# A change to a kernel

A Trainium2 kernel in Tile. Each change is traced through the code before it is run; then its result is given, and at the end why.

## The inputs

From the reference program:

~~~python
D_MODEL = 1024
BATCH = 1
SEQ = 1024
DEPTH = 1
HEAD_DIM = 64
N_Q_HEADS = 8
N_KV_HEADS = 2
WINDOW = 128
ATT_BLOCK = 128
N_BUCKETS = 32
MAX_DISTANCE = 128
REC_HEADS = 4
REC_KEY_DIM = 128
REC_VAL_DIM = 128
REC_CHUNK = 64
D_FF = 2816
PLE_DIM = 256
EPS = 1e-6
ATT_Q_W = N_Q_HEADS * HEAD_DIM
ATT_KV_W = N_KV_HEADS * HEAD_DIM
REC_K_W = REC_HEADS * REC_KEY_DIM
REC_V_W = REC_HEADS * REC_VAL_DIM
IN_W = ATT_Q_W + 2 * ATT_KV_W + 2 * REC_K_W + 2 * REC_V_W + 2 * D_MODEL
kernel_name = "hybrid_swa_hgrn2_macaron_block"
_drawn_inputs = setup_inputs
def setup_inputs(seed: int = 0) -> dict:
    key = jax.random.key(seed)
    ks = jax.random.split(key, 24)
    f32 = jnp.float32
    def nrm(k, shape, scale):
        return jax.random.normal(k, shape, f32) * scale
    def gain(k, shape):
        return 1.0 + 0.05 * jax.random.normal(k, shape, f32)
    return {
        "x": nrm(ks[0], (BATCH, SEQ, D_MODEL), 1.0),
        "p": nrm(ks[1], (DEPTH, BATCH, SEQ, PLE_DIM), 1.0),
        "rel_bias": nrm(ks[2], (N_BUCKETS, N_Q_HEADS), 0.5),
        "lb_param": nrm(ks[3], (DEPTH + 1, REC_K_W), 1.0),
        "norm_ffn1": gain(ks[4], (DEPTH, D_MODEL)),
        "w_ffn1_in": nrm(ks[5], (DEPTH, D_MODEL, 2 * D_FF), D_MODEL ** -0.5),
        "w_ffn1_out": nrm(ks[6], (DEPTH, D_FF, D_MODEL), D_FF ** -0.5),
        "norm_mix": gain(ks[7], (DEPTH, D_MODEL)),
        "w_in": nrm(ks[8], (DEPTH, D_MODEL, IN_W), D_MODEL ** -0.5),
        "attn_sinks": nrm(ks[9], (DEPTH, N_Q_HEADS), 1.0),
        "rec_norm": gain(ks[10], (DEPTH, REC_VAL_DIM)),
        "w_att_proj": nrm(ks[11], (DEPTH, ATT_Q_W, D_MODEL), ATT_Q_W ** -0.5),
        "w_rec_proj": nrm(ks[12], (DEPTH, REC_V_W, D_MODEL), REC_V_W ** -0.5),
        "w_out": nrm(ks[13], (DEPTH, D_MODEL, D_MODEL), D_MODEL ** -0.5),
        "norm_ffn2": gain(ks[14], (DEPTH, D_MODEL)),
        "w_ffn2_in": nrm(ks[15], (DEPTH, D_MODEL, 2 * D_FF), D_MODEL ** -0.5),
        "w_ffn2_out": nrm(ks[16], (DEPTH, D_FF, D_MODEL), D_FF ** -0.5),
        "norm_ple": gain(ks[17], (DEPTH, D_MODEL)),
        "w_ple_gate": nrm(ks[18], (DEPTH, D_MODEL, D_MODEL), D_MODEL ** -0.5),
        "w_ple_proj": nrm(ks[19], (DEPTH, PLE_DIM, D_MODEL), PLE_DIM ** -0.5),
        "norm_final": gain(ks[20], (D_MODEL,)),
    }
def setup_inputs(seed=0):
    import zlib
    import numpy as np
    out = dict(_drawn_inputs(seed))
    spreads = {}
    factors = {'norm_ffn1': 2.678,
     'attn_sinks': 8.0,
     'rec_norm': 3.9,
     'norm_ffn2': 3.284,
     'norm_ple': 54.312,
     'rel_bias': 3.733}
    for name, (base, spread) in spreads.items():
        noise = np.random.default_rng([zlib.crc32(name.encode()), seed]).standard_normal(out[name].shape)
        drawn = base * np.exp(spread * noise) if base else spread * noise
        out[name] = __import__('jax').numpy.asarray(drawn.astype(out[name].dtype))
    for name, factor in factors.items():
        out[name] = (out[name] * factor).astype(out[name].dtype)
    return out
~~~

## The kernel

This version passes the check below.

~~~python
from contextlib import ExitStack
import concourse.bass as bass
import concourse.tile as tile
from concourse import bass_utils, mybir
from concourse._compat import with_exitstack
F32 = mybir.dt.float32
F32R = mybir.dt.float32r
I32 = mybir.dt.int32
AF = mybir.ActivationFunctionType
ALU = mybir.AluOpType
AX = mybir.AxisListType
P = 128
T = 1024
HB = 512
D = 1024
DC = D // P
DFF = 2816
FC = DFF // P
PLE = 256
EPS = 1e-6
NEG = -1e30
ATT_SCALE = 64 ** -0.5
C_AQ, C_AK, C_AV, C_RQ, C_RF, C_RI, C_RG, C_GA, C_GB = 0, 512, 640, 768, 1280, 1792, 2304, 2816, 3840
NB = T // P
HALVES = (slice(0, HB), slice(HB, T))
R_FFN1, R_MIX, R_FFN2, R_PLE, R_FINAL, R_LB0, R_LB1, R_REC = 0, 8, 16, 24, 32, 40, 44, 48
N_ROWS = 49
@with_exitstack
def kernel_body(ctx: ExitStack, tc: tile.TileContext, x, p, rel_bias, lb_param, norm_ffn1, w_ffn1_in,
                      w_ffn1_out, norm_mix, w_in, attn_sinks, rec_norm, w_att_proj, w_rec_proj, w_out,
                      norm_ffn2, w_ffn2_in, w_ffn2_out, norm_ple, w_ple_gate, w_ple_proj, norm_final,
                      c_ident, c_onehot, c_negrow, c_levels, out):
    nc = tc.nc
    const = ctx.enter_context(tc.tile_pool(name="const", bufs=1))
    blk_pool = ctx.enter_context(tc.tile_pool(name="blk", bufs=38))
    stage = ctx.enter_context(tc.tile_pool(name="stage", bufs=3))
    scr_pool = ctx.enter_context(tc.tile_pool(name="scr", bufs=5))
    small = ctx.enter_context(tc.tile_pool(name="small", bufs=3))
    psum = ctx.enter_context(tc.tile_pool(name="psum", bufs=8, space=bass.MemoryType.PSUM))
    dram = ctx.enter_context(tc.tile_pool(name="dram", bufs=1, space=bass.MemoryType.DRAM))
    def blk(dt=F32, name="blk"):
        return blk_pool.tile([P, T], dt, name=name, tag="blk")
    def scr(name="scr"):
        return scr_pool.tile([P, HB], F32, name=name, tag="scr")
    def bank():
        return psum.tile([P, HB], F32, name="ps", tag="ps")
    def f32(t):
        return t.bitcast(F32)
    ident = const.tile([P, P], F32, name="ident")
    nc.sync.dma_start(ident, c_ident)
    levels = const.tile([P, 7 * 64], I32, name="levels")
    ones = const.tile([P, 1], F32, name="ones")
    nc.vector.memset(ones, 1.0)
    def split(src, dt_hi, dt_lo, hi_eng=None, lo_eng=None):
        (hi_eng or nc.scalar.copy)(dt_hi, src)
        (lo_eng or nc.vector).tensor_sub(dt_lo, src, f32(dt_hi))
    def load_w(src, kc):
        raw = stage.tile([P, kc * P], F32, name="wraw", tag="wraw")
        if callable(src):
            src(raw)
        else:
            nc.sync.dma_start(raw.rearrange("p (k c) -> p k c", c=P), src)
        hi = stage.tile([P, kc * P], F32R, name="whi", tag="whi")
        lo = stage.tile([P, kc * P], F32R, name="wlo", tag="wlo")
        split(raw, hi, lo)
        return hi, lo
    def passes(w, k, xhi, xlo):
        wh = w[0][:, k * P:(k + 1) * P]
        wl = w[1][:, k * P:(k + 1) * P]
        return (wh, xhi[k]), (wh, xlo[k]), (wl, xhi[k])
    side = []
    def side_step():
        if side:
            side[0][0] -= 1
            if side[0][0] == 0:
                side.pop(0)[1]()
    def gemm_steps(w, kc, xhi, xlo, ps):
        for k in range(kc):
            for n, (wk, xk) in enumerate(passes(w, k, xhi, xlo)):
                for b in range(2):
                    nc.tensor.matmul(ps[b], wk, xk[:, HALVES[b]], start=(k == 0 and n == 0),
                                     stop=(k == kc - 1 and n == 2))
            side_step()
            yield
    def gemm(src, kc, xhi, xlo):
        w = load_w(src, kc)
        ps = [bank(), bank()]
        for _ in gemm_steps(w, kc, xhi, xlo, ps):
            pass
        return ps
    def cols(w, c, n=P, k0=0, kc=DC):
        return w[k0 * P:(k0 + kc) * P, c:c + n].rearrange("(k p) c -> p k c", p=P)
    def stats(acc, n_feat, nt=NB):
        ps = bank()
        for t in range(nt):
            nc.tensor.matmul(ps[:, t:t + 1], acc[:, t * P:(t + 1) * P], ones, start=True, stop=True)
        v = small.tile([P, nt], F32, name="st_v", tag="st_v")
        nc.vector.tensor_scalar(v, ps[:, 0:nt], 1.0 / n_feat, EPS, ALU.mult, ALU.add)
        s = small.tile([P, nt], F32, name="st_s", tag="st_s")
        nc.scalar.activation(s, v, AF.Sqrt)
        r = small.tile([P, nt], F32, name="st_r", tag="st_r")
        nc.vector.reciprocal(r, s)
        for _ in range(1):
            r2 = small.tile([P, nt], F32, name="st_r2", tag="st_r2")
            nc.vector.tensor_mul(r2, r, r)
            nc.vector.tensor_mul(r2, r2, v)
            nc.vector.tensor_scalar(r2, r2, -0.5, 1.5, ALU.mult, ALU.add)
            rn = small.tile([P, nt], F32, name="st_r", tag="st_r")
            nc.vector.tensor_mul(rn, r, r2)
            r = rn
        return r
    def bcast(r, name):
        rb = blk(name=name)
        for b in range(2):
            ps = bank()
            for t in range(4):
                nc.tensor.transpose(ps[:, t * P:(t + 1) * P], r[:, 4 * b + t:4 * b + t + 1].to_broadcast([P, P]),
                                    ident)
            nc.scalar.copy(rb[:, HALVES[b]], ps)
        return rb
    R = {}
    def stats_later(acc, name):
        def first():
            R["r"] = stats(acc, D)
        def second():
            R["rstd"] = bcast(R["r"], "rstd")
        side.extend([[4, first], [3, second]])
    def add_square(acc, h, c):
        if c == 0:
            nc.scalar.activation(acc, h, AF.Square)
        else:
            for sl in HALVES:
                sq = scr("sq")
                nc.scalar.activation(sq, h[:, sl], AF.Square)
                nc.gpsimd.tensor_add(acc[:, sl], acc[:, sl], sq)
    def prep(h, gcol, name):
        hi = blk(F32R, name + "h")
        lo = blk(F32R, name + "l")
        for sl in HALVES:
            nc.scalar.activation(hi[:, sl], h[:, sl], AF.Copy, scale=gcol)
            nc.vector.scalar_tensor_tensor(lo[:, sl], h[:, sl], gcol, f32(hi)[:, sl], ALU.mult, ALU.subtract)
        return hi, lo
    rows = const.tile([64, P], F32, name="rows")
    nc.sync.dma_start(rows[R_FFN1:R_FFN1 + DC, :], norm_ffn1.rearrange("o (c q) -> (o c) q", q=P))
    xcol = []
    for c in range(DC):
        r = blk(name="xcol")
        for b in range(2):
            nc.sync.dma_start(r[:, HALVES[b]].rearrange("p (t q) -> p t q", q=P),
                              x[0, HALVES[b], c * P:(c + 1) * P].rearrange("(t p) q -> p t q", p=P))
        xcol.append(r)
    for r0, src in ((R_MIX, norm_mix), (R_FFN2, norm_ffn2), (R_PLE, norm_ple)):
        nc.scalar.dma_start(rows[r0:r0 + DC, :], src.rearrange("o (c q) -> (o c) q", q=P))
    nc.scalar.dma_start(rows[R_FINAL:R_FINAL + DC, :], norm_final.rearrange("(c q) -> c q", q=P))
    nc.scalar.dma_start(rows[R_LB0:R_LB0 + 8, :], lb_param.rearrange("l (c q) -> (l c) q", q=P))
    nc.scalar.dma_start(rows[R_REC:R_REC + 1, :], rec_norm)
    pcol = const.tile([P, N_ROWS], F32, name="pcol")
    def gain(r, c):
        return pcol[:, r + c:r + c + 1]
    ps = bank()
    nc.tensor.transpose(ps[:, 0:DC], rows[0:DC, :], ident[0:DC, 0:DC])
    nc.vector.tensor_copy(pcol[:, 0:DC], ps[:, 0:DC])
    hT = []
    acc = blk(name="acc")
    xg = []
    for c in range(DC):
        h = blk(name="hT")
        hi = blk(F32R, "xgh")
        lo = blk(F32R, "xgl")
        for b, sl in enumerate(HALVES):
            ps = bank()
            for t in range(4):
                nc.tensor.transpose(ps[:, t * P:(t + 1) * P], xcol[c][:, (4 * b + t) * P:(4 * b + t + 1) * P], ident)
            nc.scalar.activation(hi[:, sl], ps, AF.Copy, scale=gain(R_FFN1, c))
            nc.vector.scalar_tensor_tensor(lo[:, sl], ps, gain(R_FFN1, c), f32(hi)[:, sl], ALU.mult, ALU.subtract)
            (nc.vector.tensor_copy if b else nc.scalar.copy)(h[:, sl], ps)
        hT.append(h)
        xg.append((hi, lo))
    def first_stats():
        for c in range(DC):
            add_square(acc, hT[c], c)
    def first_acc():
        R["r"] = stats(acc, D)
    def first_rstd():
        R["rstd"] = bcast(R["r"], "rstd")
    side.extend([[6, first_stats], [9, first_acc], [1, first_rstd]])
    def small_params():
        ps = bank()
        nc.tensor.transpose(ps[:, 0:N_ROWS], rows[0:N_ROWS, :], ident[0:N_ROWS, 0:N_ROWS])
        nc.vector.tensor_copy(pcol[:, DC:], ps[:, DC:N_ROWS])
    sinks = const.tile([P, 8], F32, name="sinks")
    lb = const.tile([P, 4], F32, name="lb")
    lb1 = const.tile([P, 4], F32, name="lb1")
    reld = dram.tile([8, P * 384], F32, name="reld")
    def parameters():
        small_params()
        nc.scalar.dma_start(levels, c_levels)
        rel_t = const.tile([32, 8], F32, name="rel_t")
        nc.scalar.dma_start(rel_t, rel_bias)
        onehot = blk(name="onehot")
        nc.scalar.dma_start(onehot[0:32, 0:384], c_onehot)
        nc.scalar.dma_start(onehot[0:8, 384:768], c_negrow)
        nc.scalar.dma_start(sinks, attn_sinks.to_broadcast([P, 8]))
        ps = bank()
        nc.tensor.matmul(ps[0:8, 0:384], rel_t, onehot[0:32, 0:384], start=True, stop=True)
        relrow = small.tile([8, 384], F32, name="relrow", bufs=1)
        nc.vector.tensor_add(relrow, ps[0:8, 0:384], onehot[0:8, 384:768])
        nc.scalar.dma_start(reld.rearrange("h (r k) -> h r k", k=384),
                            relrow.rearrange("h (o k) -> h o k", o=1).to_broadcast([8, P, 384]))
        lbm = small.tile([P, 4], F32, name="lbm", bufs=1)
        nc.vector.tensor_max(lbm, pcol[:, R_LB0:R_LB0 + 4], pcol[:, R_LB1:R_LB1 + 4])
        lbe = small.tile([P, 2, 4], F32, name="lbe", bufs=1)
        for j, r in enumerate((R_LB0, R_LB1)):
            nc.vector.tensor_sub(lbe[:, j, :], pcol[:, r:r + 4], lbm)
        nc.scalar.activation(lbe, lbe, AF.Exp)
        lbs = small.tile([P, 4], F32, name="lbs", bufs=1)
        nc.vector.tensor_add(lbs, lbe[:, 0, :], lbe[:, 1, :])
        nc.vector.reciprocal(lbs, lbs)
        nc.vector.tensor_mul(lb, lbe[:, 0, :], lbs)
        nc.vector.tensor_scalar(lb1, lb, -1.0, 1.0, ALU.mult, ALU.add)
    side.append([20, parameters])
    GROUPS = (6, 6, 5, 5)
    def swiglu(hT, xg, w_up, w_down, next_row, after):
        xhi = [a for a, _ in xg]
        xlo = [a for _, a in xg]
        f0 = 0
        nxt = []
        acc = None
        for gi, gn in enumerate(GROUPS):
            ghi, glo = [], []
            for f in range(f0, f0 + gn):
                wg = load_w(cols(w_up, f * P), DC)
                wu = load_w(cols(w_up, DFF + f * P), DC)
                pg, pu = [bank(), bank()], [bank(), bank()]
                sg = gemm_steps(wg, DC, xhi, xlo, pg)
                su = gemm_steps(wu, DC, xhi, xlo, pu)
                if f == 0:
                    for _ in zip(sg, su):
                        pass
                for _ in sg:
                    pass
                for _ in su:
                    pass
                gh, gl = blk(F32R, "gh"), blk(F32R, "gl")
                for b, sl in enumerate(HALVES):
                    a = scr("a")
                    nc.vector.tensor_mul(a, pg[b], R["rstd"][:, sl])
                    nc.scalar.activation(a, a, AF.Silu)
                    u = scr("u")
                    nc.vector.tensor_mul(u, pu[b], R["rstd"][:, sl])
                    nc.gpsimd.tensor_mul(a, a, u)
                    nc.scalar.copy(gh[:, sl], a)
                    nc.vector.tensor_sub(gl[:, sl], a, f32(gh)[:, sl])
                ghi.append(gh)
                glo.append(gl)
            last = gi == len(GROUPS) - 1
            for c in range(DC):
                ps = gemm(cols(w_down, c * P, P, f0, gn), gn, ghi, glo)
                for b, sl in enumerate(HALVES):
                    nc.vector.scalar_tensor_tensor(hT[c][:, sl], ps[b], 0.5, hT[c][:, sl], ALU.mult, ALU.add)
                if last:
                    if acc is None:
                        acc = blk(name="acc")
                    nxt.append(prep(hT[c], gain(next_row, c), "xg"))
                    add_square(acc, hT[c], c)
                    after(c)
            f0 += gn
        return nxt, acc
    hspill = dram.tile([DC, P, T], F32, name="hspill")
    def spill(c):
        nc.sync.dma_start(hspill[c], hT[c])
    xg, acc = swiglu(hT, xg, w_ffn1_in[0], w_ffn1_out[0], R_MIX, spill)
    stats_later(acc, "mix")
    W = w_in[0]
    xhi = [a for a, _ in xg]
    xlo = [a for _, a in xg]
    tasks = {}
    queue = []
    def proj_task(src, name):
        w = load_w(src, DC)
        ps = [bank(), bank()]
        yield from gemm_steps(w, DC, xhi, xlo, ps)
        o = blk(name=name)
        for b, sl in enumerate(HALVES):
            nc.vector.tensor_mul(o[:, sl], ps[b], R["rstd"][:, sl])
        tasks[name] = o
    def gate_task(j, c):
        w = load_w(cols(W, (C_GA, C_GB)[j] + c * P), DC)
        ps = [bank(), bank()]
        yield from gemm_steps(w, DC, xhi, xlo, ps)
        for b, sl in enumerate(HALVES):
            o = scr("gl")
            nc.vector.tensor_mul(o, ps[b], R["rstd"][:, sl])
            nc.sync.dma_start(gspill[j, c, :, sl], o)
    def pump(n):
        while n and queue:
            try:
                next(queue[0])
                n -= 1
            except StopIteration:
                queue.pop(0)
    def need(name):
        while name not in tasks:
            pump(1)
        return tasks.pop(name)
    def to_tok(src, name):
        o = blk(name=name)
        for b in range(2):
            ps = bank()
            for t in range(4):
                c = 4 * b + t
                nc.tensor.transpose(ps[:, t * P:(t + 1) * P], src[:, c * P:(c + 1) * P], ident)
            nc.scalar.copy(o[:, HALVES[b]], ps)
        return o
    def load_aq(i):
        def load(raw):
            rv = raw.rearrange("p (k j c) -> p k j c", j=2, c=64)
            for j in range(2):
                nc.sync.dma_start(rv[:, :, j, :], cols(W, C_AQ + (4 * j + i) * 64, 64))
        return load
    gspill = dram.tile([2, DC, P, T], F32, name="gspill")
    gates = [gate_task(j, c) for c in range(DC) for j in range(2)]
    def head_tasks(hh):
        return [proj_task(cols(W, c0 + hh * P), f"{n}{hh}")
                for n, c0 in (("ri", C_RI), ("rf", C_RF), ("rq", C_RQ), ("rg", C_RG))]
    queue += [proj_task(cols(W, C_AV), "av"), proj_task(load_aq(0), "aq0"), proj_task(cols(W, C_AK), "ak")]
    queue += [proj_task(load_aq(i), f"aq{i}") for i in range(1, 4)]
    queue += head_tasks(0) + gates[:6]
    for hh in range(1, 4):
        queue += head_tasks(hh)
    queue += gates[6:]
    bias = [blk(name="bias") for _ in range(2)]
    for j in range(2):
        src = bass.AP(reld.tensor, reld.offset + j * 4 * P * 384 + 127, [[383, P], [P * 384, 4], [1, 256]])
        nc.scalar.dma_start(bias[j].rearrange("p (h k) -> p h k", k=256), src)
    avT = need("av")
    aq = {0: need("aq0")}
    av = to_tok(avT, "av")
    ak = need("ak")
    def attention(i, u, q, dst):
        n0 = 2 * u
        s = blk(name="s")
        sv = s.rearrange("p (j n k) -> p j n k", j=2, n=2)
        for j in range(2):
            ps = bank()
            rows_ = slice(64 * j, 64 * j + 64)
            for m in range(2):
                n = n0 + m
                k0 = max(n - 1, 0) * P
                k1 = (n + 1) * P
                off = m * 256 + 256 - (k1 - k0)
                nc.tensor.matmul(ps[:, off:(m + 1) * 256], q[rows_, n * P:(n + 1) * P], ak[rows_, k0:k1],
                                 start=True, stop=True)
            bj = bias[j][:, i * 256:(i + 1) * 256]
            pv = ps.rearrange("p (n k) -> p n k", n=2)
            if n0 == 0:
                nc.vector.memset(sv[:, j, 0, 0:P], NEG)
                nc.vector.scalar_tensor_tensor(sv[:, j, 0, P:], pv[:, 0, P:], ATT_SCALE, bj[:, P:],
                                               ALU.mult, ALU.add)
                nc.vector.scalar_tensor_tensor(sv[:, j, 1, :], pv[:, 1, :], ATT_SCALE, bj, ALU.mult, ALU.add)
            else:
                nc.vector.scalar_tensor_tensor(
                    sv[:, j], pv, ATT_SCALE, bj.rearrange("p (o k) -> p o k", o=1).to_broadcast([P, 2, 256]),
                    ALU.mult, ALU.add)
        sink = sinks[:, i:i + 5:4].rearrange("p (j o) -> p j o", o=1).to_broadcast([P, 2, 2])
        m4 = small.tile([P, 2, 2], F32, name="m4", tag="m4")
        nc.vector.tensor_reduce(m4, sv, AX.X, ALU.max)
        nc.vector.tensor_max(m4, m4, sink)
        d4 = small.tile([P, 2, 2], F32, name="d4", tag="d4")
        nc.vector.tensor_sub(d4, sink, m4)
        nm4 = small.tile([P, 2, 2], F32, name="nm4", tag="nm4")
        nc.vector.tensor_scalar_mul(nm4, m4, -1.0)
        den = small.tile([P, 2, 2], F32, name="den", tag="den")
        for j in range(2):
            for m in range(2):
                nc.scalar.activation(sv[:, j, m, :], sv[:, j, m, :], AF.Exp, bias=nm4[:, j, m:m + 1],
                                     accum_out=den[:, j, m:m + 1])
        nc.scalar.activation(d4, d4, AF.Exp)
        nc.vector.tensor_add(den, den, d4)
        nc.vector.reciprocal(den, den)
        nc.vector.tensor_tensor(
            out=s.rearrange("p (a k) -> p a k", k=256), in0=s.rearrange("p (a k) -> p a k", k=256),
            in1=den.rearrange("p j (n o) -> p (j n) o", o=1).to_broadcast([P, 4, 256]), op=ALU.mult)
        yield
        sts = []
        for j in range(2):
            pt = bank()
            for a in range(4):
                if n0 == 0 and a == 0:
                    continue
                nc.tensor.transpose(pt[:, a * P:(a + 1) * P], s[:, (4 * j + a) * P:(4 * j + a + 1) * P], ident)
            a0 = P if n0 == 0 else 0
            st = scr("pT")
            nc.scalar.copy(st[:, a0:], pt[:, a0:])
            sts.append(st)
        yield
        po = bank()
        for j in range(2):
            st = sts[j]
            for m in range(2):
                n = n0 + m
                ks = [kb for kb in range(2) if n - 1 + kb >= 0]
                for kb in ks:
                    nc.tensor.matmul(po[64 * j:64 * j + 64, m * P:(m + 1) * P],
                                     av[:, (n - 1 + kb) * P + 64 * j:(n - 1 + kb) * P + 64 * j + 64],
                                     st[:, (2 * m + kb) * P:(2 * m + kb + 1) * P],
                                     start=(kb == ks[0]), stop=(kb == 1))
        nc.scalar.copy(dst[:, n0 * P:(n0 + 2) * P], po[:, 0:2 * P])
    def split_blk(src, name):
        hi, lo = blk(F32R, name + "h"), blk(F32R, name + "l")
        for sl in HALVES:
            split(src[:, sl], hi[:, sl], lo[:, sl])
        return hi, lo
    atts = []
    units = []
    outs = []
    for step in range(16 + 2):
        if step < 16:
            i, u = divmod(step, 4)
            if u == 0:
                q = aq.pop(0) if i == 0 else need(f"aq{i}")
                o = blk(name="att")
                outs.append(o)
            units.append(attention(i, u, q, o))
            next(units[step])
            pump(2)
        if 1 <= step <= 16:
            next(units[step - 1])
            pump(2)
        if step >= 2:
            next(units[step - 2], None)
            pump(2)
            if step % 4 == 1:
                atts.append(split_blk(outs[(step - 2) // 4], "as"))
    def pairs(ap, b):
        v = ap.rearrange("p (n x b) -> p n x b", x=2, b=b)
        return v[:, :, 0, :], v[:, :, 1, :]
    def hgrn(hh):
        vT = need(f"ri{hh}")
        f = need(f"rf{hh}")
        q = need(f"rq{hh}")
        rg = need(f"rg{hh}")
        k = blk(name="rk")
        for sl in HALVES:
            nc.scalar.activation(f[:, sl], f[:, sl], AF.Sigmoid)
            nc.vector.tensor_scalar(f[:, sl], f[:, sl], lb1[:, hh:hh + 1], lb[:, hh:hh + 1], ALU.mult, ALU.add)
            nc.vector.tensor_scalar(k[:, sl], f[:, sl], -1.0, 1.0, ALU.mult, ALU.add)
        nc.scalar.activation(rg, rg, AF.Sigmoid)
        yield
        vtok = to_tok(vT, "ri")
        yield
        at = blk(name="at")
        for b in range(2):
            ps = bank()
            for t in range(4):
                cs = slice((4 * b + t) * P, (4 * b + t + 1) * P)
                nc.tensor.matmul(ps[:, t * P:(t + 1) * P], k[:, cs], q[:, cs], start=True, stop=True)
            nc.vector.tensor_tensor(
                out=at[:, HALVES[b]].rearrange("p (c t) -> p c t", t=P), in0=ps.rearrange("p (c t) -> p c t", t=P),
                in1=ident.rearrange("p (o t) -> p o t", o=1).to_broadcast([P, 4, P]), op=ALU.mult)
        yield
        nc.gpsimd.tensor_mul(q, q, f)
        yield
        qs, ks, fl = q, k, f
        for lv in range(7):
            b = 1 << lv
            nb = 64 // b
            ps = bank()
            qu = qs.rearrange("p (c n x b) -> p c n x b", c=NB, x=2, b=b)[:, :, :, 1, :]
            for c in range(NB):
                nc.tensor.matmul(ps[:, c * 64:(c + 1) * 64], ks[:, c * P:(c + 1) * P], qu[:, c],
                                 start=True, stop=True)
            nc.vector.copy_predicated(
                at.rearrange("p (c n x b) -> p c n x b", c=NB, x=2, b=b)[:, :, :, 1, :],
                levels[:, lv * 64:(lv + 1) * 64].rearrange("p (o n b) -> p o n b", o=1, b=b)
                .to_broadcast([P, NB, nb, b]),
                ps.rearrange("p (c n b) -> p c n b", c=NB, b=b))
            n = T // b // 2
            fv = fl[:, 0:2 * n].rearrange("p (n x) -> p n x", x=2)
            fL, fU = fv[:, :, 0:1], fv[:, :, 1:2]
            kl, _ = pairs(ks, b)
            _, qu2 = pairs(qs, b)
            nc.gpsimd.tensor_tensor(out=qu2, in0=qu2, in1=fL.to_broadcast([P, n, b]), op=ALU.mult)
            nc.vector.tensor_tensor(out=kl, in0=kl, in1=fU.to_broadcast([P, n, b]), op=ALU.mult)
            fn = scr("F")
            nc.vector.tensor_tensor(out=fn[:, 0:n].rearrange("p (n x) -> p n x", x=1), in0=fL, in1=fU, op=ALU.mult)
            fl = fn
            yield
        kt = to_tok(ks, "kst")
        yield
        S = blk(name="S")
        dps = [bank(), bank()]
        for c in range(NB - 1):
            cs = slice(c * P, (c + 1) * P)
            d = dps[c // 4][:, (c % 4) * P:(c % 4 + 1) * P]
            nc.tensor.matmul(d, kt[:, cs], vtok[:, cs], start=True, stop=True)
            nx = S[:, (c + 1) * P:(c + 2) * P]
            if c == 0:
                nc.vector.tensor_copy(nx, d)
            else:
                nc.vector.scalar_tensor_tensor(nx, S[:, cs], fl[:, c:c + 1], d, ALU.mult, ALU.add)
        yield
        yield
        o = blk(name="rec")
        for b in range(2):
            ps = bank()
            for t in range(4):
                c = 4 * b + t
                cs = slice(c * P, (c + 1) * P)
                nc.tensor.matmul(ps[:, t * P:(t + 1) * P], vtok[:, cs], at[:, cs], start=True, stop=(c == 0))
                if c:
                    nc.tensor.matmul(ps[:, t * P:(t + 1) * P], S[:, cs], qs[:, cs], start=False, stop=True)
            nc.scalar.copy(o[:, HALVES[b]], ps)
        sq = blk(name="rsq")
        nc.scalar.activation(sq, o, AF.Square)
        yield
        r = stats(sq, P)
        yield
        rr = bcast(r, "rrstd")
        nc.gpsimd.tensor_mul(rg, rg, rr)
        nc.vector.scalar_tensor_tensor(o, o, gain(R_REC, 0), rg, ALU.mult, ALU.mult)
        recs.append(o)
    recs = []
    for hh in range(4):
        for _ in hgrn(hh):
            pump(2)
    recs = [split_blk(a, "rs") for a in recs]
    while queue:
        pump(1)
    def load_att_proj(c):
        def load(raw):
            for j in range(2):
                nc.sync.dma_start(
                    raw[64 * j:64 * j + 64, :].rearrange("p (k c) -> p k c", c=P),
                    w_att_proj[0, 256 * j:256 * j + 256, c * P:(c + 1) * P].rearrange("(k p) c -> p k c", p=64))
        return load
    def load_gates(c):
        g = []
        for j in range(2):
            t = blk(name="gate")
            nc.sync.dma_start(t, gspill[j, c])
            nc.scalar.activation(t, t, AF.Sigmoid)
            g.append(t)
        return g
    ms = []
    gts = {0: load_gates(0)}
    for c in range(DC):
        if c + 1 < DC:
            gts[c + 1] = load_gates(c + 1)
        ga, gb = gts.pop(c)
        pa = gemm(load_att_proj(c), 4, [a for a, _ in atts], [a for _, a in atts])
        pb = gemm(cols(w_rec_proj[0], c * P, P, 0, 4), 4, [a for a, _ in recs], [a for _, a in recs])
        mh, ml = blk(F32R, "mh"), blk(F32R, "ml")
        for b, sl in enumerate(HALVES):
            nc.vector.tensor_mul(ga[:, sl], pa[b], ga[:, sl])
            nc.vector.tensor_mul(gb[:, sl], pb[b], gb[:, sl])
            nc.gpsimd.tensor_add(ga[:, sl], ga[:, sl], gb[:, sl])
            split(ga[:, sl], mh[:, sl], ml[:, sl])
        ms.append((mh, ml))
    acc = blk(name="acc")
    xg = []
    for c in range(DC):
        h = blk(name="hT")
        nc.sync.dma_start(h, hspill[c])
        ps = gemm(cols(w_out[0], c * P), DC, [a for a, _ in ms], [a for _, a in ms])
        for b, sl in enumerate(HALVES):
            nc.vector.tensor_add(h[:, sl], ps[b], h[:, sl])
        xg.append(prep(h, gain(R_FFN2, c), "xg"))
        add_square(acc, h, c)
        nc.sync.dma_start(hspill[c], h)
    stats_later(acc, "f2")
    hT = []
    for c in range(DC):
        h = blk(name="hT")
        nc.sync.dma_start(h, hspill[c])
        hT.append(h)
    xg, acc = swiglu(hT, xg, w_ffn2_in[0], w_ffn2_out[0], R_PLE, lambda c: None)
    stats_later(acc, "ple")
    prow = [blk(name="prow") for _ in range(2)]
    for c in range(2):
        nc.sync.dma_start(prow[c].rearrange("p (t q) -> p t q", q=P),
                          p[0, 0, :, c * P:(c + 1) * P].rearrange("(t p) q -> p t q", p=P))
    pt = []
    orow = {}
    def embed():
        for j in range(2):
            ph, pl = blk(F32R, "ph"), blk(F32R, "pl")
            for b, sl in enumerate(HALVES):
                ps = bank()
                for t in range(4):
                    nc.tensor.transpose(ps[:, t * P:(t + 1) * P],
                                        prow[j][:, (4 * b + t) * P:(4 * b + t + 1) * P], ident)
                split(ps, ph[:, sl], pl[:, sl])
            pt.append((ph, pl))
    def product(src, kc, xs, sl):
        w = load_w(src, kc)
        ps = bank()[:, 0:sl.stop - sl.start]
        for k in range(kc):
            for n, (wk, xk) in enumerate(passes(w, k, [a for a, _ in xs], [a for _, a in xs])):
                nc.tensor.matmul(ps, wk, xk[:, sl], start=(k == 0 and n == 0), stop=(k == kc - 1 and n == 2))
            side_step()
        return ps
    def turn(c, t0, n, hg):
        ps = bank()
        for t in range(n):
            nc.tensor.transpose(ps[:, t * P:(t + 1) * P], hg[:, t * P:(t + 1) * P], ident)
            (nc.scalar.copy if t % 2 else nc.vector.tensor_copy)(
                orow[t0 + t][:, c * P:(c + 1) * P], ps[:, t * P:(t + 1) * P])
    def final(t0, n, acc):
        r = stats(acc, D, n)
        for t in range(n):
            o = orow.pop(t0 + t)
            if t % 2:
                nc.scalar.activation(o, o, AF.Copy, scale=r[:, t:t + 1])
            else:
                nc.vector.tensor_scalar_mul(o, o, r[:, t:t + 1])
            nc.sync.dma_start(out[0, (t0 + t) * P:(t0 + t + 1) * P, :], o)
    turns, finals = [], []
    for g0, gn in ((0, 4), (4, 2), (6, 2)):
        sl = slice(g0 * P, (g0 + gn) * P)
        width = gn * P
        acc = scr_pool.tile([P, HB], F32, name="facc", tag="facc", bufs=2)[:, 0:width]
        for c in range(DC):
            pg = product(cols(w_ple_gate[0], c * P), DC, xg, sl)
            if not pt:
                embed()
            if turns:
                turn(*turns.pop(0))
            if c == 1 and finals:
                final(*finals.pop(0))
            if c == 0:
                for t in range(gn):
                    orow[g0 + t] = blk(name="orow")
            pp = product(cols(w_ple_proj[0], c * P, P, 0, 2), 2, pt, sl)
            h = hT[c][:, sl]
            g = scr("g")[:, 0:width]
            nc.vector.tensor_mul(g, pg, R["rstd"][:, sl])
            nc.scalar.activation(g, g, AF.Sigmoid)
            nc.vector.tensor_mul(g, pp, g)
            nc.vector.tensor_add(h, h, g)
            hg = scr("hg")[:, 0:width]
            nc.gpsimd.tensor_scalar_mul(hg, h, gain(R_FINAL, c))
            if c == 0:
                nc.scalar.activation(acc, h, AF.Square)
            else:
                sq = scr("sq")[:, 0:width]
                nc.scalar.activation(sq, h, AF.Square)
                nc.vector.tensor_add(acc, acc, sq)
            turns.append((c, g0, gn, hg))
        finals.append((g0, gn, acc))
    turn(*turns.pop(0))
    final(*finals.pop(0))
_INS = ['x', 'p', 'rel_bias', 'lb_param', 'norm_ffn1', 'w_ffn1_in', 'w_ffn1_out', 'norm_mix', 'w_in',
        'attn_sinks', 'rec_norm', 'w_att_proj', 'w_rec_proj', 'w_out', 'norm_ffn2', 'w_ffn2_in', 'w_ffn2_out',
        'norm_ple', 'w_ple_gate', 'w_ple_proj', 'norm_final']
def _constants():
    import numpy as np
    ident = np.eye(P, dtype=np.float32)
    dist = 255 - np.arange(384)
    n = np.maximum(dist, 0)
    large = 16 + (np.log(np.maximum(n, 1) / 16) / np.log(128 / 16) * 16).astype(np.int32)
    bucket = np.where(n < 16, n, np.minimum(large, 31))
    valid = (dist >= 0) & (dist < 128)
    onehot = ((np.arange(32)[:, None] == bucket[None, :]) & valid[None, :]).astype(np.float32)
    negrow = np.broadcast_to(np.where(valid, 0.0, NEG).astype(np.float32), (8, 384))
    lev = np.zeros((P, 7, 64), np.int32)
    s = np.arange(P)
    for lv in range(7):
        b = 1 << lv
        u = np.arange(P).reshape(-1, 2, b)[:, 1, :].reshape(-1)
        lev[:, lv, :] = ((s[:, None] // (2 * b)) == (u[None, :] // (2 * b))) & ((s[:, None] // b) % 2 == 0)
    return [("ident", ident), ("onehot", onehot), ("negrow", negrow), ("levels", lev.reshape(P, 7 * 64))]
def kernel(**inputs):
    import numpy as _np
    import concourse.bacc as _bacc
    import concourse.tile as _tile
    from concourse import mybir as _mybir
    from concourse.bass_utils import run_bass_kernel_spmd as _run
    nc = _bacc.Bacc("TRN2", target_bir_lowering=False, num_devices=1)
    arrays, args = {}, []
    for name, a in [(n, inputs[n]) for n in _INS] + _constants():
        a = _np.ascontiguousarray(a)
        arrays[f"in_{name}_dram"] = a
        args.append(nc.dram_tensor(f"in_{name}_dram", a.shape, _mybir.dt.from_np(a.dtype),
                                   kind="ExternalInput").ap())
    args.append(nc.dram_tensor("out_0_dram", (1, T, D), F32, kind="ExternalOutput").ap())
    with _tile.TileContext(nc) as tc:
        kernel_body(tc, *args)
    r = _run(nc, [arrays], core_ids=[0])
    return r.results[0]["out_0_dram"]
~~~

## The check

Each version is built for the chip and then run in the instruction-level simulator with its race detector on. The run must end, and the outputs must be finite and agree with the reference within bounds. A version can fail by a data race, a semaphore race, a deadlock, NaN or inf, wrong values, a read of memory that it has not written, or a refusal by the build. The simulator fills memory that was never written with NaN and refuses most reads of bytes that still belong to an earlier tile. Tile gives a tile its slot at its first write; tiles of one tag take their slots in the order in which the code first writes them, while other ready work may be reordered; a deadlock over slots is found when the kernel is built. The race detector takes semaphore waits and drains, with what follows from them, as order. Queue order serves between TensorE's matmuls and transposes, except in the row-tile case below; on another engine it does not order a compute instruction's write after an earlier compute instruction's read, whatever the distance. It also counts as data races, when nothing orders them, two engines on one PSUM bank and 32-partition quadrant, reads included; two matmuls from different row tiles of one tiling mode into one bank and quadrant; and two Pool instructions in which different Q7 cores both read or both write the same 16 partitions, the cores being counted from each operand's start partition. A wait on an engine's compute instruction covers its earlier compute instructions. Most reads of SBUF or PSUM bytes last written under another tensor's name are refused, padding included.

## Change 1, to the kernel above

~~~diff
--- before.py
+++ after.py
@@ -49,17 +49,22 @@
     ident = const.tile([P, P], F32, name="ident")
     nc.sync.dma_start(ident, c_ident)
     levels = const.tile([P, 7 * 64], I32, name="levels")
-    ones = const.tile([P, 1], F32, name="ones")
-    nc.vector.memset(ones, 1.0)
+    warm = const.tile([P, 1], F32, name="warm")
+    nc.vector.memset(warm, 0.0)
+    nc.scalar.activation(warm, warm, AF.Silu)
     def split(src, dt_hi, dt_lo, hi_eng=None, lo_eng=None):
         (hi_eng or nc.scalar.copy)(dt_hi, src)
         (lo_eng or nc.vector).tensor_sub(dt_lo, src, f32(dt_hi))
-    def load_w(src, kc):
+    def load_raw(src, kc):
         raw = stage.tile([P, kc * P], F32, name="wraw", tag="wraw")
         if callable(src):
             src(raw)
         else:
             nc.sync.dma_start(raw.rearrange("p (k c) -> p k c", c=P), src)
+        return raw
+    def load_w(src, kc):
+        return split_w(load_raw(src, kc), kc)
+    def split_w(raw, kc):
         hi = stage.tile([P, kc * P], F32R, name="whi", tag="whi")
         lo = stage.tile([P, kc * P], F32R, name="wlo", tag="wlo")
         split(raw, hi, lo)
@@ -91,11 +96,15 @@
     def cols(w, c, n=P, k0=0, kc=DC):
         return w[k0 * P:(k0 + kc) * P, c:c + n].rearrange("(k p) c -> p k c", p=P)
     def stats(acc, n_feat, nt=NB):
-        ps = bank()
-        for t in range(nt):
-            nc.tensor.matmul(ps[:, t:t + 1], acc[:, t * P:(t + 1) * P], ones, start=True, stop=True)
         v = small.tile([P, nt], F32, name="st_v", tag="st_v")
-        nc.vector.tensor_scalar(v, ps[:, 0:nt], 1.0 / n_feat, EPS, ALU.mult, ALU.add)
+        for t0 in range(0, nt, 4):
+            n = min(4, nt - t0)
+            ps = bank()
+            for t in range(n):
+                nc.tensor.transpose(ps[:, t * P:(t + 1) * P], acc[:, (t0 + t) * P:(t0 + t + 1) * P], ident)
+            nc.vector.tensor_reduce(v[:, t0:t0 + n], ps[:, 0:n * P].rearrange("p (t q) -> p t q", q=P), AX.X,
+                                    ALU.add)
+        nc.vector.tensor_scalar(v, v, 1.0 / n_feat, EPS, ALU.mult, ALU.add)
         s = small.tile([P, nt], F32, name="st_s", tag="st_s")
         nc.scalar.activation(s, v, AF.Sqrt)
         r = small.tile([P, nt], F32, name="st_r", tag="st_r")
@@ -124,6 +133,7 @@
             R["r"] = stats(acc, D)
         def second():
             R["rstd"] = bcast(R["r"], "rstd")
+        R.pop("rstd", None)
         side.extend([[4, first], [3, second]])
     def add_square(acc, h, c):
         if c == 0:
@@ -142,18 +152,31 @@
         return hi, lo
     rows = const.tile([64, P], F32, name="rows")
     nc.sync.dma_start(rows[R_FFN1:R_FFN1 + DC, :], norm_ffn1.rearrange("o (c q) -> (o c) q", q=P))
-    xcol = []
-    for c in range(DC):
+    def load_x(c):
         r = blk(name="xcol")
         for b in range(2):
             nc.sync.dma_start(r[:, HALVES[b]].rearrange("p (t q) -> p t q", q=P),
                               x[0, HALVES[b], c * P:(c + 1) * P].rearrange("(t p) q -> p t q", p=P))
-        xcol.append(r)
+        return r
+    W1 = w_ffn1_in[0]
+    xcol, raws = [], []
+    for c in range(DC):
+        xcol.append(load_x(c))
+        if c in (1, 3):
+            raws.append(load_raw(cols(W1, DFF * len(raws)), DC))
     for r0, src in ((R_MIX, norm_mix), (R_FFN2, norm_ffn2), (R_PLE, norm_ple)):
-        nc.scalar.dma_start(rows[r0:r0 + DC, :], src.rearrange("o (c q) -> (o c) q", q=P))
-    nc.scalar.dma_start(rows[R_FINAL:R_FINAL + DC, :], norm_final.rearrange("(c q) -> c q", q=P))
-    nc.scalar.dma_start(rows[R_LB0:R_LB0 + 8, :], lb_param.rearrange("l (c q) -> (l c) q", q=P))
-    nc.scalar.dma_start(rows[R_REC:R_REC + 1, :], rec_norm)
+        nc.sync.dma_start(rows[r0:r0 + DC, :], src.rearrange("o (c q) -> (o c) q", q=P))
+    nc.sync.dma_start(rows[R_FINAL:R_FINAL + DC, :], norm_final.rearrange("(c q) -> c q", q=P))
+    nc.sync.dma_start(rows[R_LB0:R_LB0 + 8, :], lb_param.rearrange("l (c q) -> (l c) q", q=P))
+    nc.sync.dma_start(rows[R_REC:R_REC + 1, :], rec_norm)
+    nc.sync.dma_start(levels, c_levels)
+    rel_t = const.tile([32, 8], F32, name="rel_t")
+    nc.sync.dma_start(rel_t, rel_bias)
+    onehot = blk(name="onehot")
+    nc.sync.dma_start(onehot[0:32, 0:384], c_onehot)
+    nc.sync.dma_start(onehot[0:8, 384:768], c_negrow)
+    sinks = const.tile([P, 8], F32, name="sinks")
+    nc.sync.dma_start(sinks, attn_sinks.to_broadcast([P, 8]))
     pcol = const.tile([P, N_ROWS], F32, name="pcol")
     def gain(r, c):
         return pcol[:, r + c:r + c + 1]
@@ -163,6 +186,7 @@
     hT = []
     acc = blk(name="acc")
     xg = []
+    firsts = []
     for c in range(DC):
         h = blk(name="hT")
         hi = blk(F32R, "xgh")
@@ -176,36 +200,36 @@
             (nc.vector.tensor_copy if b else nc.scalar.copy)(h[:, sl], ps)
         hT.append(h)
         xg.append((hi, lo))
+        if c in (1, 3):
+            firsts.append(split_w(raws.pop(0), DC))
     def first_stats():
         for c in range(DC):
-            add_square(acc, hT[c], c)
+            for b, sl in enumerate(HALVES):
+                if c == 0:
+                    nc.scalar.activation(acc[:, sl], hT[c][:, sl], AF.Square)
+                else:
+                    sq = scr("sq")
+                    nc.scalar.activation(sq, hT[c][:, sl], AF.Square)
+                    (nc.vector if b else nc.gpsimd).tensor_add(acc[:, sl], acc[:, sl], sq)
     def first_acc():
         R["r"] = stats(acc, D)
     def first_rstd():
         R["rstd"] = bcast(R["r"], "rstd")
-    side.extend([[6, first_stats], [9, first_acc], [1, first_rstd]])
+    side.extend([[4, first_stats], [16, first_acc], [3, first_rstd]])
     def small_params():
         ps = bank()
         nc.tensor.transpose(ps[:, 0:N_ROWS], rows[0:N_ROWS, :], ident[0:N_ROWS, 0:N_ROWS])
         nc.vector.tensor_copy(pcol[:, DC:], ps[:, DC:N_ROWS])
-    sinks = const.tile([P, 8], F32, name="sinks")
     lb = const.tile([P, 4], F32, name="lb")
     lb1 = const.tile([P, 4], F32, name="lb1")
     reld = dram.tile([8, P * 384], F32, name="reld")
     def parameters():
         small_params()
-        nc.scalar.dma_start(levels, c_levels)
-        rel_t = const.tile([32, 8], F32, name="rel_t")
-        nc.scalar.dma_start(rel_t, rel_bias)
-        onehot = blk(name="onehot")
-        nc.scalar.dma_start(onehot[0:32, 0:384], c_onehot)
-        nc.scalar.dma_start(onehot[0:8, 384:768], c_negrow)
-        nc.scalar.dma_start(sinks, attn_sinks.to_broadcast([P, 8]))
         ps = bank()
         nc.tensor.matmul(ps[0:8, 0:384], rel_t, onehot[0:32, 0:384], start=True, stop=True)
         relrow = small.tile([8, 384], F32, name="relrow", bufs=1)
         nc.vector.tensor_add(relrow, ps[0:8, 0:384], onehot[0:8, 384:768])
-        nc.scalar.dma_start(reld.rearrange("h (r k) -> h r k", k=384),
+        nc.sync.dma_start(reld.rearrange("h (r k) -> h r k", k=384),
                             relrow.rearrange("h (o k) -> h o k", o=1).to_broadcast([8, P, 384]))
         lbm = small.tile([P, 4], F32, name="lbm", bufs=1)
         nc.vector.tensor_max(lbm, pcol[:, R_LB0:R_LB0 + 4], pcol[:, R_LB1:R_LB1 + 4])
@@ -218,8 +242,23 @@
         nc.vector.reciprocal(lbs, lbs)
         nc.vector.tensor_mul(lb, lbe[:, 0, :], lbs)
         nc.vector.tensor_scalar(lb1, lb, -1.0, 1.0, ALU.mult, ALU.add)
-    side.append([20, parameters])
+    side.append([30, parameters])
     GROUPS = (6, 6, 5, 5)
+    def activate(waiting, ghi, glo):
+        while waiting:
+            pg, pu = waiting.pop(0)
+            gh, gl = blk(F32R, "gh"), blk(F32R, "gl")
+            for b, sl in enumerate(HALVES):
+                a = scr("a")
+                nc.vector.tensor_mul(a, pg[b], R["rstd"][:, sl])
+                nc.scalar.activation(a, a, AF.Silu)
+                u = scr("u")
+                nc.vector.tensor_mul(u, pu[b], R["rstd"][:, sl])
+                nc.gpsimd.tensor_mul(a, a, u)
+                nc.scalar.copy(gh[:, sl], a)
+                nc.vector.tensor_sub(gl[:, sl], a, f32(gh)[:, sl])
+            ghi.append(gh)
+            glo.append(gl)
     def swiglu(hT, xg, w_up, w_down, next_row, after):
         xhi = [a for a, _ in xg]
         xlo = [a for _, a in xg]
@@ -227,32 +266,25 @@
         nxt = []
         acc = None
         for gi, gn in enumerate(GROUPS):
-            ghi, glo = [], []
+            ghi, glo, waiting = [], [], []
             for f in range(f0, f0 + gn):
-                wg = load_w(cols(w_up, f * P), DC)
-                wu = load_w(cols(w_up, DFF + f * P), DC)
-                pg, pu = [bank(), bank()], [bank(), bank()]
+                start = len(firsts) > 0
+                if start:
+                    wg, wu = firsts.pop(0), firsts.pop(0)
+                else:
+                    wg = load_w(cols(w_up, f * P), DC)
+                    wu = load_w(cols(w_up, DFF + f * P), DC)
+                pg = [bank(), bank()]
                 sg = gemm_steps(wg, DC, xhi, xlo, pg)
-                su = gemm_steps(wu, DC, xhi, xlo, pu)
-                if f == 0:
-                    for _ in zip(sg, su):
+                if not start:
+                    for _ in sg:
                         pass
-                for _ in sg:
-                    pass
-                for _ in su:
-                    pass
-                gh, gl = blk(F32R, "gh"), blk(F32R, "gl")
-                for b, sl in enumerate(HALVES):
-                    a = scr("a")
-                    nc.vector.tensor_mul(a, pg[b], R["rstd"][:, sl])
-                    nc.scalar.activation(a, a, AF.Silu)
-                    u = scr("u")
-                    nc.vector.tensor_mul(u, pu[b], R["rstd"][:, sl])
-                    nc.gpsimd.tensor_mul(a, a, u)
-                    nc.scalar.copy(gh[:, sl], a)
-                    nc.vector.tensor_sub(gl[:, sl], a, f32(gh)[:, sl])
-                ghi.append(gh)
-                glo.append(gl)
+                pu = [bank(), bank()]
+                for _ in gemm_steps(wu, DC, xhi, xlo, pu):
+                    next(sg, None)
+                waiting.append((pg, pu))
+                if "rstd" in R:
+                    activate(waiting, ghi, glo)
             last = gi == len(GROUPS) - 1
             for c in range(DC):
                 ps = gemm(cols(w_down, c * P, P, f0, gn), gn, ghi, glo)
@@ -332,7 +364,7 @@
     bias = [blk(name="bias") for _ in range(2)]
     for j in range(2):
         src = bass.AP(reld.tensor, reld.offset + j * 4 * P * 384 + 127, [[383, P], [P * 384, 4], [1, 256]])
-        nc.scalar.dma_start(bias[j].rearrange("p (h k) -> p h k", k=256), src)
+        nc.sync.dma_start(bias[j].rearrange("p (h k) -> p h k", k=256), src)
     avT = need("av")
     aq = {0: need("aq0")}
     av = to_tok(avT, "av")
@@ -582,7 +614,12 @@
                           p[0, 0, :, c * P:(c + 1) * P].rearrange("(t p) q -> p t q", p=P))
     pt = []
     orow = {}
+    wps = []
     def embed():
+        for k in range(2):
+            raw = blk(name="wpraw")
+            nc.sync.dma_start(raw, w_ple_proj[0, k * P:(k + 1) * P, :])
+            wps.append(split_blk(raw, "wp"))
         for j in range(2):
             ph, pl = blk(F32R, "ph"), blk(F32R, "pl")
             for b, sl in enumerate(HALVES):
@@ -592,8 +629,7 @@
                                         prow[j][:, (4 * b + t) * P:(4 * b + t + 1) * P], ident)
                 split(ps, ph[:, sl], pl[:, sl])
             pt.append((ph, pl))
-    def product(src, kc, xs, sl):
-        w = load_w(src, kc)
+    def product(w, kc, xs, sl):
         ps = bank()[:, 0:sl.stop - sl.start]
         for k in range(kc):
             for n, (wk, xk) in enumerate(passes(w, k, [a for a, _ in xs], [a for _, a in xs])):
@@ -610,46 +646,64 @@
         r = stats(acc, D, n)
         for t in range(n):
             o = orow.pop(t0 + t)
-            if t % 2:
-                nc.scalar.activation(o, o, AF.Copy, scale=r[:, t:t + 1])
-            else:
-                nc.vector.tensor_scalar_mul(o, o, r[:, t:t + 1])
-            nc.sync.dma_start(out[0, (t0 + t) * P:(t0 + t + 1) * P, :], o)
+            nc.scalar.activation(o[:, HALVES[0]], o[:, HALVES[0]], AF.Copy, scale=r[:, t:t + 1])
+            nc.vector.tensor_scalar_mul(o[:, HALVES[1]], o[:, HALVES[1]], r[:, t:t + 1])
+            for sl in HALVES:
+                nc.sync.dma_start(out[0, (t0 + t) * P:(t0 + t + 1) * P, sl], o[:, sl])
     turns, finals = [], []
-    for g0, gn in ((0, 4), (4, 2), (6, 2)):
-        sl = slice(g0 * P, (g0 + gn) * P)
-        width = gn * P
-        acc = scr_pool.tile([P, HB], F32, name="facc", tag="facc", bufs=2)[:, 0:width]
-        for c in range(DC):
-            pg = product(cols(w_ple_gate[0], c * P), DC, xg, sl)
-            if not pt:
-                embed()
-            if turns:
-                turn(*turns.pop(0))
-            if c == 1 and finals:
-                final(*finals.pop(0))
-            if c == 0:
-                for t in range(gn):
-                    orow[g0 + t] = blk(name="orow")
-            pp = product(cols(w_ple_proj[0], c * P, P, 0, 2), 2, pt, sl)
-            h = hT[c][:, sl]
-            g = scr("g")[:, 0:width]
-            nc.vector.tensor_mul(g, pg, R["rstd"][:, sl])
-            nc.scalar.activation(g, g, AF.Sigmoid)
-            nc.vector.tensor_mul(g, pp, g)
-            nc.vector.tensor_add(h, h, g)
-            hg = scr("hg")[:, 0:width]
+    def gate_chunk(c, t0, n, acc, wg):
+        sl = slice(t0 * P, (t0 + n) * P)
+        width = n * P
+        pg = product(wg, DC, xg, sl)
+        if not pt:
+            embed()
+        while turns:
+            turn(*turns.pop(0))
+        pp = bank()[:, 0:width]
+        for k in range(2):
+            for i, (j, m) in enumerate(((0, 0), (0, 1), (1, 0))):
+                nc.tensor.matmul(pp, wps[k][j][:, c * P:(c + 1) * P], pt[k][m][:, sl], start=(k + i == 0),
+                                 stop=(k + i == 3))
+        while finals and finals[0][3] <= 0:
+            final(*finals.pop(0)[:3])
+        for f in finals:
+            f[3] -= 1
+        h = hT[c][:, sl]
+        g = scr("g")[:, 0:width]
+        nc.vector.tensor_mul(g, pg, R["rstd"][:, sl])
+        nc.scalar.activation(g, g, AF.Sigmoid)
+        nc.vector.tensor_mul(g, pp, g)
+        nc.vector.tensor_add(h, h, g)
+        hg = scr("hg")[:, 0:width]
+        if c == DC - 1:
+            nc.vector.tensor_scalar_mul(hg, h, gain(R_FINAL, c))
+        else:
             nc.gpsimd.tensor_scalar_mul(hg, h, gain(R_FINAL, c))
-            if c == 0:
-                nc.scalar.activation(acc, h, AF.Square)
-            else:
-                sq = scr("sq")[:, 0:width]
-                nc.scalar.activation(sq, h, AF.Square)
-                nc.vector.tensor_add(acc, acc, sq)
-            turns.append((c, g0, gn, hg))
-        finals.append((g0, gn, acc))
-    turn(*turns.pop(0))
-    final(*finals.pop(0))
+        if c == 0:
+            for t in range(n):
+                orow[t0 + t] = blk(name="orow")
+            nc.scalar.activation(acc, h, AF.Square)
+        else:
+            sq = scr("sq")[:, 0:width]
+            nc.scalar.activation(sq, h, AF.Square)
+            nc.vector.tensor_add(acc, acc, sq)
+        turns.append((c, t0, n, hg))
+        if c == DC - 1:
+            finals.append([t0, n, acc, 0])
+    for parts in ([(0, 4, 0)], [(4, 2, 0), (6, 2, 1)]):
+        fa = scr_pool.tile([P, HB], F32, name="facc", tag="facc", bufs=2)
+        accs = [fa[:, (t0 % 4) * P:(t0 % 4 + n) * P] for t0, n, _ in parts]
+        ws = {}
+        for c in range(DC + parts[-1][2]):
+            if c < DC:
+                ws[c] = load_w(cols(w_ple_gate[0], c * P), DC)
+            for (t0, n, lag), acc in zip(parts, accs):
+                if 0 <= c - lag < DC:
+                    gate_chunk(c - lag, t0, n, acc, ws[c - lag])
+    while turns:
+        turn(*turns.pop(0))
+    for f in finals:
+        final(*f[:3])
 _INS = ['x', 'p', 'rel_bias', 'lb_param', 'norm_ffn1', 'w_ffn1_in', 'w_ffn1_out', 'norm_mix', 'w_in',
         'attn_sinks', 'rec_norm', 'w_att_proj', 'w_rec_proj', 'w_out', 'norm_ffn2', 'w_ffn2_in', 'w_ffn2_out',
         'norm_ple', 'w_ple_gate', 'w_ple_proj', 'norm_final']
~~~

### Trace

**1. Hunks in order.**
- `ones` is replaced by `warm`, which gets a memset and a Silu.
- `load_w` is divided into `load_raw` and `split_w` (tags wraw, whi, wlo).
- `stats` uses transposes plus `tensor_reduce`, one bank per four blocks.
- `stats_later` pops `R["rstd"]`.
- x loads are interleaved with two raw weight loads. Parameter loads move to the sync queue and move earlier, so `onehot` (blk) lives longer.
- `firsts` holds the two split weights. `first_stats` works by halves, and the side counts become 4, 16, 3, 30.
- `activate` takes (pg, pu) pairs from `waiting`.
- The `reld` write and the `bias` reads go to sync.
- The tail has resident `wps`, `gate_chunk`, a lag schedule, and output by halves.

**2. `stats`.** Is the sum over the right axis? `acc` is [feature partition, token]. The transpose of block t gives ps[token, feature], viewed as "p (t q)". Reducing q gives v[token, t], the same layout as the old matmul with ones.
- nt=8: t0=0 and t0=4 fill v[:, 0:4] and v[:, 4:8].
- nt=4: one trip. nt=2: n=2 reads only ps[:, 0:256], which the two transposes wrote.

VectorE may read PSUM, and there is one PSUM input. Every v column is written before the in-place `tensor_scalar`. `ones` has no remaining reader in the printed code.

**3. `warm`.** It is written by the memset before the Silu reads it. Silu(0)=0, so it is finite. Its size equals that of `ones`.

**4. Early weights.** `raws` receives cols(W1, 0) at c=1 and cols(W1, DFF) at c=3, taking two of three wraw slots. `split_w(raws.pop(0), DC)` at c=1 and c=3 gives `firsts` = [gate, up]. `wg, wu = firsts.pop(0), firsts.pop(0)` matches. At f=1 the gate takes the third whi slot, and the up weights wait for a slot that the f=0 matmuls free, which are already issued. No cycle arises.

**5. Is `R["rstd"]` there whenever it is read, and do eight banks suffice?**
At f=0, `start` is true. Each trip of the up loop runs one up step and then `next(sg, None)`: eight of each, sixteen side steps. Since `sg` issues the k=7 matmuls before its eighth yield, both groups finish. `first_stats` runs at step 4. The key is absent at step 16, so four banks stay in `waiting`.

At f=1, `sg` covers steps 17 to 24 with two more banks, so six are held. `first_acc` at step 20 uses the last two, which the reduces free. `first_rstd` at step 23 uses two, freed by ScalarE copies. `pu` then takes those two, so eight are held. After step 32 the key exists and `activate` handles f=0 then f=1, in the order that `ghi` needs. None of the releases of the rotating pair depends on the six held banks, so this does not lock.

`parameters` comes at step 53, inside the f=3 gate gemm. Two banks belong to it, f=2's four are already under `activate`, and two are needed in turn. That fits.

**6. Later uses of the popped key.** For mix, the first projection has eight side steps. The counts 4 and 3 set the key at step 7, before its `R["rstd"]`. In swiglu 2, f=0 is not a `start`, so `sg` runs eight steps first and the key is set. At the tail, the first `product` has eight side steps and the key is read after it. The old value has no reader after each pop, since the gate tasks drain through `while queue` before "f2".

**7. blk slots, 38.** In the first phase: 8 xcol, 1 onehot, 24 for hT and xg make 33, then acc 34. Afterwards xcol frees. In group 0: hT 8, xg 16, rstd 1, g 12 make 37. `onehot` has its last reader at step 53, inside f=3, so it would add one at most, 38. `acc` is gone after step 20. It fits.

In the tail: hT 8, xg 16, rstd 1, prow 2, wpraw 2, wps 4, ph/pl 4 make 37. Once prow and wpraw free, 33 plus four orow is 37. The orow tiles for t0=4 are first written in a `turn` after `final(0, 4)` has been issued. They may wait for the output DMAs, which need nothing from them.

**8. `first_stats` and parameters.** Half 0 is added on GpSimd, half 1 on VectorE, after ScalarE wrote each half at c=0. Every operand spans all 128 partitions from 0, so each Q7 core keeps its own partitions. Tile supplies the cross-engine waits. rows 0 to 48 are all loaded before the transpose of 49 rows. `onehot` is read only at [0:32, 0:384] and [0:8, 384:768], both written. `sinks` and `rel_t` are defined before their use.

Could `bias` on sync overtake the `reld` write? The Trainium skill's DMA page says two DMAs through one engine are not ordered without the completion semaphore. Here `reld` is a Tile DRAM tile and `src` uses `reld.tensor`, so the wait comes from Tile's dependency tracking, not from the queue. The queue change removes no explicit wait. Nor does a sync queue standing at `bias` hold up its own producer, issued long before.

**9. `wps` and the projection.** raw[k] is w_ple_proj[0, 128k:128k+128, :], [128, 1024]. The slice c*P gives a [128, 128] stationary operand. Pairs (0,0), (0,1), (1,0) are hi·hi, hi·lo, lo·hi. `start=(k + i == 0)` holds only at k=0, i=0. `stop=(k + i == 3)` holds only at k=1, i=2. One bank holds one group, and `embed` has filled `wps` and `pt` before the first read.

**10. Lag schedule.** Part one is (0, 4), c=0..7. Part two: trip 0 runs t0=4 c=0; trip 1 runs t0=4 c=1 and t0=6 c=0; trip 7 runs t0=4 c=7 and t0=6 c=6; trip 8 runs only t0=6 c=7 with ws[7]. Two weight sets overlap, and there are three slots.

Each chunk drains `turns` before its own g, hg and sq, so one hg is outstanding and five scr slots suffice. Is `final` ever ahead of the last turn? The entry is appended with its turn at c=7; the next chunk runs the turns first, then `finals[0][3] <= 0`. The end loop drains turns first too. `fa` slices are [0:512], then [0:256] and [256:512], each written at its own c=0.

**11. `final`.** ScalarE scales columns 0:512, VectorE 512:1024, each with r[:, t]; two DMAs write disjoint halves of `out`. All columns are covered.

**12. Weighing.** No fault is established. The riskiest new access is `activate` reading banks held over from f=0. It is closed by `if "rstd" in R:` together with step 5's count of exactly eight banks. The next tightest is blk at 38 with `onehot` alive, closed by its last reader falling in f=3. The forecast is a pass, the residual risk being slot pressure under the scheduler.

Verdict before the run: it passes the check (chance of passing: 87 in 100).

### Result

The version passed the check.

## Why change 1 passed

A near version deadlocked:

~~~text
DeadlockException: Deadlock detected!
Tile whi_15101 (needed by I-15103, InstTensorCopy from kernel.py::56) is waiting for a slot of tag 'whi' (without tag= or offset=, a tile's tag is its name) of pool 'stage' (bufs=3); all of that tag's slots are held by whi_14998, whi_15004, whi_15095.
Tile wraw_15305 (needed by I-15306, InstDMACopy from kernel.py::63) is waiting for a slot of tag 'wraw' (without tag= or offset=, a tile's tag is its name) of pool 'stage' (bufs=3); all of that tag's slots are held by wraw_15099, wraw_15199, wraw_15205.
If the tiles on a line above must be live at the same time, raise bufs= for their tag or give some of them another tag.
[cut]
~~~

From that version to this one:

~~~diff
--- before.py
+++ after.py
@@ -615,5 +615,10 @@
     pt = []
     orow = {}
+    wps = []
     def embed():
+        for k in range(2):
+            raw = blk(name="wpraw")
+            nc.sync.dma_start(raw, w_ple_proj[0, k * P:(k + 1) * P, :])
+            wps.append(split_blk(raw, "wp"))
         for j in range(2):
             ph, pl = blk(F32R, "ph"), blk(F32R, "pl")
@@ -647,5 +652,5 @@
                 nc.sync.dma_start(out[0, (t0 + t) * P:(t0 + t + 1) * P, sl], o[:, sl])
     turns, finals = [], []
-    def gate_chunk(c, t0, n, acc, wg, wp):
+    def gate_chunk(c, t0, n, acc, wg):
         sl = slice(t0 * P, (t0 + n) * P)
         width = n * P
@@ -655,5 +660,9 @@
         while turns:
             turn(*turns.pop(0))
-        pp = product(wp, 2, pt, sl)
+        pp = bank()[:, 0:width]
+        for k in range(2):
+            for i, (j, m) in enumerate(((0, 0), (0, 1), (1, 0))):
+                nc.tensor.matmul(pp, wps[k][j][:, c * P:(c + 1) * P], pt[k][m][:, sl], start=(k + i == 0),
+                                 stop=(k + i == 3))
         while finals and finals[0][3] <= 0:
             final(*finals.pop(0)[:3])
@@ -688,8 +697,8 @@
         for c in range(DC + parts[-1][2]):
             if c < DC:
-                ws[c] = (load_w(cols(w_ple_gate[0], c * P), DC), load_w(cols(w_ple_proj[0], c * P, P, 0, 2), 2))
+                ws[c] = load_w(cols(w_ple_gate[0], c * P), DC)
             for (t0, n, lag), acc in zip(parts, accs):
                 if 0 <= c - lag < DC:
-                    gate_chunk(c - lag, t0, n, acc, *ws[c - lag])
+                    gate_chunk(c - lag, t0, n, acc, ws[c - lag])
     while turns:
         turn(*turns.pop(0))
~~~

The easiest place to break was the lag schedule over the weight tags `whi`, `wlo` and `wraw`, with `bufs=3`. In the second part, trip c runs the t0=4 chunk with `ws[c]` and then the t0=6 chunk with `ws[c - lag]`. Two sets are therefore live. The line `ws[c] = load_w(cols(w_ple_gate[0], c * P), DC)` makes each set one tile per tag, so two of three `whi` and `wlo` slots are held; a `wraw` tile is free after its split. `wps`, split once in `embed` into blk tiles, replaces the second load.

The near version loaded two tiles per tag for each set. Trip 0 took two slots, trip 1's gate the third, and trip 1's projection needed a fourth. This matches the message: `whi_15101` waits while `whi_14998`, `whi_15004` (likely the earlier pair) and `whi_15095` hold all three. The earlier pair is released only after the t0=6 chunk, whose banks are first written after the t0=4 chunk's `pp`, which needs the waiting tile. The `wraw` line follows: `wraw_15099`, likely the source of the blocked split, keeps its slot.

The deciding rule, from the check and the message, is that tiles of one tag are first written in code order and simultaneously live tiles must fit `bufs`. The mapping of ids to trips is inferred.

On a chip. No chip run of this version is shown, and a pass in the simulator leaves that open.

The trace in hindsight. Step 10 decided the case: "Two weight sets overlap, and there are three slots", with trip 1 and trip 8 traced by hand; step 9 shows the projection weights resident in `wps`. Step 12 ranked the held banks of `activate` and the blk total as the riskiest places, whereas the near version broke on the weight slots. The recounts of steps 5 and 7 hold: side actions at 4, 20, 23 and 53, eight banks held, 37 blk tiles in the tail. Step 8 rested on Tile's tracking of `reld` through the hand-built `bass.AP`, and how Tile does that is not printed; the pass settles that for the checker, along with the slot pressure left open in step 12.

To carry over. When a lagged schedule keeps an older weight set live beside the current one, multiply the tiles per set of each tag by the live sets and compare with `bufs`, counting a reader that can run only after a tile still waiting for a slot.
